# A change to a kernel

A Trainium2 kernel in raw Bass. Each change is traced through the code before it is run; then its result is given, and at the end why.

## The inputs

From the reference program:

~~~python
D_MODEL = 1024
BATCH = 1
SEQ = 1024
DEPTH = 2
CTX_LEN = 256
GRID_W = 64
N_MIXERS = 2
N_HEADS = 16
N_KV_HEADS = 4
HEAD_DIM = D_MODEL // N_HEADS
GROUP = N_HEADS // N_KV_HEADS
Q_WIDTH = N_HEADS * HEAD_DIM
KV_WIDTH = N_KV_HEADS * HEAD_DIM
WINDOW = 128
Q_BLOCK = 128
ROPE_BASE = 10000.0
AXIS_ROT = HEAD_DIM // 2
F_GROUPS = 4
N_EXPERTS = 64
TOP_K = 8
N_EXPERT_GROUPS = 8
TOPK_GROUPS = 4
EXPERT_FF = D_MODEL // 4
SHARED_FF = D_MODEL // 4
ROUTED_SCALE = 2.5
MOE_BLOCK = 128
N_ATTN_LAYERS = (DEPTH + N_MIXERS - 1) // N_MIXERS
N_FNET_LAYERS = DEPTH // N_MIXERS
DEEPNORM_ALPHA = (2.0 * DEPTH) ** 0.25
DEEPNORM_BETA = (8.0 * DEPTH) ** -0.25
LN_EPS = 1e-5
MOD_EPS = 1e-6
kernel_name = "hybrid_swa_fnet_moe_diffusion_trunk"
_drawn_inputs = setup_inputs
def setup_inputs(seed: int = 0) -> dict:
    key = jax.random.key(seed)
    ks = jax.random.split(key, 20)
    f32 = jnp.float32
    D = D_MODEL
    def nrm(k, shape, s):
        return jax.random.normal(k, shape, f32) * s
    qkv_col_scale = jnp.concatenate([jnp.ones((Q_WIDTH + KV_WIDTH,), f32),
                                     jnp.full((KV_WIDTH,), DEEPNORM_BETA, f32)])
    return {
        "x": nrm(ks[0], (BATCH, SEQ, D), 1.0),
        "c": nrm(ks[1], (BATCH, D), 1.0),
        "ctx": nrm(ks[2], (BATCH, CTX_LEN, D), 1.0),
        "c_ctx": nrm(ks[3], (D,), 1.0),
        "w_ada": nrm(ks[4], (DEPTH, D, 6 * D), D ** -0.5),
        "b_ada": nrm(ks[5], (DEPTH, 6 * D), 0.02),
        "ln_g": 1.0 + nrm(ks[6], (DEPTH, 2, D), 0.02),
        "ln_b": nrm(ks[7], (DEPTH, 2, D), 0.02),
        "attn_w_qkv": nrm(ks[8], (N_ATTN_LAYERS, D, Q_WIDTH + 2 * KV_WIDTH), D ** -0.5) * qkv_col_scale,
        "attn_w_o": nrm(ks[9], (N_ATTN_LAYERS, Q_WIDTH, D), Q_WIDTH ** -0.5 * DEEPNORM_BETA),
        "attn_sinks": nrm(ks[10], (N_ATTN_LAYERS, N_HEADS), 0.5),
        "fnet_w": nrm(ks[11], (N_FNET_LAYERS, D, D), D ** -0.5 * DEEPNORM_BETA),
        "router_w": nrm(ks[12], (DEPTH, D, N_EXPERTS), D ** -0.5),
        "router_bias": nrm(ks[13], (DEPTH, N_EXPERTS), 0.01),
        "exp_w_gate": nrm(ks[14], (DEPTH, N_EXPERTS, D, EXPERT_FF), D ** -0.5),
        "exp_w_up": nrm(ks[15], (DEPTH, N_EXPERTS, D, EXPERT_FF), D ** -0.5),
        "exp_w_down": nrm(ks[16], (DEPTH, N_EXPERTS, EXPERT_FF, D), EXPERT_FF ** -0.5 * DEEPNORM_BETA),
        "sh_w_gate": nrm(ks[17], (DEPTH, D, SHARED_FF), D ** -0.5),
        "sh_w_up": nrm(ks[18], (DEPTH, D, SHARED_FF), D ** -0.5),
        "sh_w_down": nrm(ks[19], (DEPTH, SHARED_FF, D), SHARED_FF ** -0.5 * DEEPNORM_BETA),
    }
def setup_inputs(seed=0):
    import zlib
    import numpy as np
    out = dict(_drawn_inputs(seed))
    spreads = {}
    factors = {'attn_sinks': 8.0}
    for name, (base, spread) in spreads.items():
        noise = np.random.default_rng([zlib.crc32(name.encode()), seed]).standard_normal(out[name].shape)
        drawn = base * np.exp(spread * noise) if base else spread * noise
        out[name] = __import__('jax').numpy.asarray(drawn.astype(out[name].dtype))
    for name, factor in factors.items():
        out[name] = (out[name] * factor).astype(out[name].dtype)
    return out
~~~

## The kernel

This version passes the check below. Parts that the changes do not touch are left out, as marked.

~~~python
from contextlib import ExitStack
import numpy as np
import concourse.bass as bass
from concourse import mybir
F32 = mybir.dt.float32
BF16 = mybir.dt.bfloat16
I32 = mybir.dt.int32
U32 = mybir.dt.uint32
ALU = mybir.AluOpType
ACT = mybir.ActivationFunctionType
AX = mybir.AxisListType.X
ds = bass.ds
P = 128
D = 1024
SEQ = 1024
CTX = 256
KT = D // P
NT = SEQ // P
# ... lines 19 to 23 left out
EXPERTS, TOP_K, GROUPS, TOP_GROUPS = 64, 8, 8, 4
# ... lines 25 to 33 left out
UNIT = 32
# ... lines 35 to 53 left out
    def __init__(self, eng, sem, base=0):
        self.eng, self.sem, self.base, self.n = eng, sem, base, 0
# ... lines 56 to 84 left out
    first, last = {}, {}
# ... lines 86 to 112 left out
    before = np.where(p[:, None] <= p[None, :], 0, gone)
    after = np.where(p[None, :] <= p[:, None], 0, gone)
# ... lines 115 to 135 left out
        turns, _, last = schedule(l)
# ... lines 137 to 156 left out
def trunk(nc, A, out):
# ... lines 158 to 164 left out
    with ExitStack() as whole:
# ... lines 166 to 173 left out
            def sem(name):
                made.append(nc.alloc_semaphore(name + tag))
                return made[-1]
# ... lines 177 to 183 left out
        sb, _, sem = pools(whole)
# ... lines 185 to 197 left out
        def fetch_early(sp, layer):
            if layer == 0:
                sp.dma_start(mod[:, 0:2 * D], acc_dram[:, 0]).then_inc(early_sum_in, 16)
            else:
                for j, name in enumerate(("ln_g", "ln_b")):
                    sp.dma_start(mod[:, j * D:(j + 1) * D], A[name][layer, 1:2].to_broadcast([P, D])).then_inc(early_ln_in, 16)
# ... lines 204 to 218 left out
        def normalise(dve, link, r, z, out, eps, n, mul=None, add=None, view=lambda a: a, tmp=None, before=None):
# ... lines 220 to 246 left out
        def project_qkv(kT, v, modc, mask, sink):
# ... lines 248 to 253 left out
            with ExitStack() as ctx:
# ... lines 255 to 308 left out
                def place(n):
                    i, rest = divmod(n, 2 * KT)
                    return ROUNDS[i] + divmod(rest, 2)
                with nc.Block(no_gpsimd_drain=True) as block:
                    @block.sync
                    def _(sp):
# ... lines 315 to 318 left out
                        def later_slice(n):
                            l, q, k, h = place(n)
# ... lines 321 to 326 left out
                        def keep_acc(n):
                            l, q, k, h = place(n)
# ... lines 329 to 350 left out
                        sp.dma_start(sink[:], A["attn_sinks"][0:1].to_broadcast([P, HEADS])).then_inc(first_in, 16)
# ... lines 352 to 375 left out
                    def _(dve):
# ... lines 377 to 383 left out
                        dve.tensor_copy(rows[:], silu[:].unsqueeze(3).to_broadcast([P, 2, KT, B])).then_inc(rows_done, 1)
# ... lines 385 to 405 left out
                        def rotate(s, t):
# ... lines 407 to 411 left out
                            cs = rope[:, t:t + 1, 0:HD].to_broadcast([P, n, HD])
# ... lines 413 to 417 left out
                            for half in range(2):
                                for b in range(2):
                                    last = dve.tensor_tensor(dst[:, :, half, b, :], src[:, :, half, 1 - b, :],
                                                             sn[:, :, half, b, :].to_broadcast([P, n, HD // 4]), ALU.mult)
                            link(last)
                            dve.tensor_tensor(t1[:, 0:QW], t1[:, 0:QW], t2[:, 0:QW], ALU.add)
                            twice = lambda b: b[:, QW:].rearrange("p (h d) -> p h d", d=HD).unsqueeze(2).to_broadcast([P, KV_HEADS, 2, HD])
                            dve.tensor_tensor(kr[:], twice(t1), twice(t2), ALU.add).then_inc(rope_done, 1)
                        def add_slices(s, half):
                            for n in range(begin[s, half], begin[s, half] + bursts[s, half]):
                                l, q, k, h = place(n)
# ... lines 429 to 447 left out
                        for s in range(N + 2):
# ... lines 449 to 462 left out
                            if 0 <= s - 1 < CT:
# ... lines 464 to 466 left out
                                dve.tensor_copy(kr[:], kk.unsqueeze(2).to_broadcast([P, KV_HEADS, 2, HD])).then_inc(rope_done, 1)
# ... lines 468 to 473 left out
                    def _(act):
# ... lines 475 to 477 left out
                        for n, i in enumerate((1, 0)):
                            act.activation(stage[:, i], acc[i], ACT.Copy).then_inc(staged, 1)
                        for n, to in enumerate((modc[:, 0:D], mod[:, 0:D])):
                            act.wait_ge(spread_mm, n + 1)
                            act.activation(to, flat2(psQ[:, 0:2]), ACT.Copy).then_inc(shift_done, 1)
                        def whole_rows(g):
                            act.wait_ge(sum_mm, g + 1)
                            act.activation(mod[:, (2 + g) * D:(3 + g) * D], psT[:].rearrange("p k c -> p (k c)"), ACT.Copy).then_inc(sum_done, 1)
                        for s in range(N + 2):
                            if 0 <= s - 1 < N:
# ... lines 488 to 490 left out
                                act.activation(v[:, slot], psQ[:, 2, KVW:], ACT.Copy)
                                after(act, rope_done, s - 1, 1)
                                act.activation(qk[:, QW:], psQ[:, 2, 0:KVW], ACT.Copy).then_inc(kv_done, 1)
                            if s < N:
                                act.wait_ge(uT_mm, s + 1)
                                after(act, mm_done, s, 1)
                                act.activation(uT[:], psT[:], ACT.Copy).then_inc(uT_done, 1)
                            if CT <= s - 1 < N:
                                act.activation(qk[:, 0:QW], psQ[:, 0:2].rearrange("p a b -> p (a b)"), ACT.Copy).then_inc(qk_done, 1)
                            if s >= N:
                                whole_rows(2 * (s - N))
                            if CT <= s - 2 < N:
# ... lines 503 to 505 left out
                                act.activation(qT[:], psqT[:], ACT.Copy).then_inc(qT_done, 1)
# ... lines 507 to 581 left out
        def attend(kT, v, w_o, oT, first_q, mask, sink):
# ... lines 583 to 587 left out
            with ExitStack() as ctx:
# ... lines 589 to 624 left out
                with nc.Block(no_gpsimd_drain=True) as block:
                    @block.sync
                    def _(sp):
# ... lines 628 to 636 left out
                        sp.dma_start(u_dram[DUMMY:, :].rearrange("p (h c) -> p h c", h=2),
                                     zero.unsqueeze(1).to_broadcast([P, 2, D // 2])).then_inc(zero_out, 16)
                        for l in range(DEPTH):
                            half = y_dram[l].rearrange("(n p j) (h c) -> j h p n c", p=P, j=2, h=2)
                            for h in range(2):
                                sp.dma_start(half[1, h], zero.unsqueeze(1).to_broadcast([P, YROWS // P, D // 2])).then_inc(zero_out, 16)
# ... lines 643 to 649 left out
                    def _(pool):
                        pool.memset(zero, 0.0).then_inc(zeroed, 1)
                        pool.wait_ge(zeroed, 1)
                        for n in range(2 * NT):
                            pool.wait_ge(den_done, n + 1)
                            at_least(pool, den_mm, n)
                            pool.tensor_copy(spread[:], den[:].rearrange("p (a i) -> p i a", a=2).unsqueeze(3).to_broadcast([P, 4, 2, HD])
# ... lines 657 to 716 left out
                    def _(act):
# ... lines 718 to 726 left out
                        def copy(p):
# ... lines 728 to 731 left out
                            act.activation(two[:, 512:2 * width(p)[1]], pair[p % 2][:, 512:2 * width(p)[1]], ACT.Copy).then_inc(copied_a, 1)
# ... lines 733 to 735 left out
                        def shares(n):
                            act.wait_ge(den_mm, n + 1)
                            at_least(act, o_done, n)
                            act.activation(share[:], psR[:], ACT.Copy).then_inc(share_done, 1)
# ... lines 740 to 828 left out
        def mix(layer, src, w, logits, place, moving, ids, skey, slots, small,
                hot, pad, idx, xg, own_sems, first_mm, yo_out, load_in, load_down, expert):
            with ExitStack() as ctx:
# ... lines 832 to 871 left out
                turns, _, _ = schedule(layer)
                hot_done, idx_own, idx_done = (own_sems[n] for n in ("hot_done", "idx_own", "idx_done"))
                gathered = gather_sems[layer]
                psT = ps("mixT", [P, KT, P])
                psY = ps("mixY", [P, 2, 512])
                psG = ps("mixG", [P, 2, FF])
                psR = ps("mixR", [P, 512])
                psD = ps("mixD", [P, 2, 512])
                psP, psC = psY[:, 0], psY[:, 1, 0:2 * E].rearrange("p (a e) -> p a e", a=2)
                psM = psY[:].rearrange("p a (t c) -> p (a t) c", c=P)
                lnp_in, sh_in, r_in, c_in = sem("lnp1_in"), sem("sh_w_in"), sem("r_in"), sem("c_in")
                own, hown, rown = sem("mix_own"), sem("sh_own"), sem("route_own")
                y_mm, u_done, wd_done = sem("y_mm"), sem("u2_done"), sem("sh_down_gated")
                uT_mm, uT_done, l_mm, l_done = (sem(n) for n in ("u2T_mm", "u2T_done", "l_mm", "l_done"))
                ut_done = sem("u2_blocks_done")
                g_mm, e_done, h_done = (sem(n) for n in ("g_mm", "sh_e_done", "sh_h_done"))
                hT_mm, hT_done, d_mm, yo_done = (sem(n) for n in ("hT_mm", "hT_done", "d_mm", "yo_done"))
                u_out = [sem(f"u_out{i}") for i in range(2)]
                sc_done, mask_done, cnt_mm, pos_mm, iota_done = (sem(n) for n in (
# ... lines 891 to 896 stand in the diff
                    def _(sp):
                        for j, name in enumerate(("ln_g", "ln_b")):
                            sp.dma_start(lnp[:, j], A[name][layer, 0:1].to_broadcast([P, D])).then_inc(lnp_in, 16)
                        sp.dma_start(wr[:], A["router_w"][layer].rearrange("(p k) n -> p k n", k=KT)).then_inc(sh_in, 16)
                        sp.dma_start(wgu[:, :, 0], A["sh_w_gate"][layer].rearrange("(p k) n -> p k n", k=KT)).then_inc(sh_in, 16)
                        sp.dma_start(wgu[:, :, 1], A["sh_w_up"][layer].rearrange("(p k) n -> p k n", k=KT)).then_inc(sh_in, 16)
                        sp.dma_start(wd[:], A["sh_w_down"][layer].rearrange("(p k) n -> p k n", k=FK)).then_inc(sh_in, 16)
                        sp.dma_start(bias[:], A["router_bias"][layer:layer + 1].to_broadcast([P, E])).then_inc(r_in, 16)
                        sp.dma_start(tri[:].bitcast(mybir.dt.uint16), A["tri"]).then_inc(r_in, 16)
                        sp.dma_start(slots[:], A["slots"]).then_inc(c_in, 16)
                        sp.dma_start(small[:], A["small"]).then_inc(c_in, 16)
                        for t in range(NT):
                            sp.wait_ge(u_done, t + 1)
                            sp.dma_start(u_dram[t * P:(t + 1) * P, :], u[:, t % 2]).then_inc(u_out[t % 2], 16)
                        for t in range(NT):
                            if t == NT - 1:
                                sp.wait_ge(ids_done, 1)
                                sp.wait_ge(y_mm, NT)
                                ex = expert(sp, ORDER[layer][0])
# ... lines 916 to 920 left out
                    def _(pool):
                        pool.iota(moving[:, :, :, 0], [[P, NT], [0, E]], base=0, channel_multiplier=0,
                                  allow_small_or_imprecise_dtypes=True)
                        pool.iota(moving[:, :, :, 1], [[0, NT], [0, E]], base=0, channel_multiplier=1,
                                  allow_small_or_imprecise_dtypes=True)
                        pool.iota(moving[:, :, :, 2], [[0, NT], [0, E]], base=1, channel_multiplier=0,
# ... lines 927 to 932 left out
                        pool.indirect_dma_start(out=xg[:, 0], out_offset=None, in_=u_dram,
                                                in_offset=bass.IndirectOffsetOnAxis(ap=idx[:, 0:1], axis=0)).then_inc(gathered[0], 16)
                    @block.vector
                    def _(dve):
                        tt, ts = dve.tensor_tensor, dve.tensor_scalar
# ... lines 938 to 952 left out
                        def hidden(t):
# ... lines 954 to 957 left out
                            link(tt(e[:], psG[:, 0], e[:], ALU.mult))
                            after(dve, hT_mm, t, 1)
                            tt(hid[:].rearrange("t (k p) -> t p k", k=FK), e[:].rearrange("t (p k) -> t p k", k=FK),
                               psG[:, 1].rearrange("t (p k) -> t p k", k=FK), ALU.mult).then_inc(h_done, 1)
                        dve.wait_ge(lnp_in, 32)
                        for t in range(NT):
                            norms(t)
                            if t == 1:
                                dve.wait_ge(sh_in, 64)
                                tt(wd[:], wd[:], gate2.unsqueeze(1).to_broadcast([P, FK, D]), ALU.mult).then_inc(wd_done, 1)
# ... lines 968 to 976 left out
                        tt(fold, ident[:, 0:E], ident[:, E:], ALU.add)
                        link(ts(sc, sc, 1.0, None, ALU.add))
                        link(dve.reciprocal(sc, sc))
                        link(tt(sel, sc, bias[:].unsqueeze(1).to_broadcast([P, NT, E]), ALU.add))
# ... lines 981 to 987 left out
                        link(tt(gs, t8[:, :, :, 0], t8[:, :, :, 1], ALU.add))
# ... lines 989 to 996 left out
                        link(tt(gm, gr, gs, ALU.is_equal))
                        link(ts(gm, gm, GONE, None, ALU.mult))
                        link(tt(sel.rearrange("p t (g e) -> p t g e", g=GROUPS), sel.rearrange("p t (g e) -> p t g e", g=GROUPS),
                                gm.unsqueeze(3).to_broadcast([P, NT, GROUPS, per]), ALU.add))
# ... lines 1001 to 1006 left out
                        link(tt(m, rep, sel, ALU.not_equal))
                        link(dve.tensor_copy(mb[:], m))
                        for t in range(NT):
                            ins = tt(cb[:, t + 1], cb[:, t], mb[:, t], ALU.add)
# ... lines 1011 to 1013 left out
                        link(tt(wt, sc, m, ALU.mult))
# ... lines 1015 to 1017 left out
                        link(tt(wt, wt, tot.unsqueeze(2).to_broadcast([P, NT, E]), ALU.mult))
# ... lines 1019 to 1021 left out
                        dve.wait_ge(cnt_mm, 1)
                        link(dve.scalar_tensor_tensor(out=key, in0=psC[:, 0], scalar=float(E), in1=slots[:, 0:E], op0=ALU.mult, op1=ALU.add))
                        link(tt(kd, key, fold, ALU.mult))
                        link(dve.tensor_reduce(keycol, kd, AX, ALU.add))
                        link(ts(gt, key, keycol, None, ALU.is_gt))
                        link(dve.tensor_reduce(rank, gt, AX, ALU.add))
                        link(tt(rank, rank, small[:, 4:5], ALU.add))
                        dve.tensor_copy(keys, keycol.to_broadcast([P, P]))
                        link(ts(perm, slots[:, 0:P], rank, None, ALU.is_equal))
                        dve.sem_inc(rank_done, 1)
                        dve.wait_ge(pos_mm, 1)
                        link(dve.scalar_tensor_tensor(out=pl, in0=psP.rearrange("p (t e) -> p t e", e=E), scalar=1.0, in1=m,
                                                      op0=ALU.add, op1=ALU.mult))
                        link(ts(pl, pl, -1.0, None, ALU.add))
                        dve.sem_inc(cat_done, 1)
                        hidden(NT - DEEP + 3)
                        dve.wait_ge(key_mm, 1)
                        dve.tensor_copy(skey[:], psC[:, 1])
                        link(dve.tensor_copy(ids[:], psC[:, 1]))
# ... lines 1041 to 1058 stand in the diff
                        link(dve.tensor_copy(moving[:, :, :, 5], rest))
                    @block.scalar
                    def _(act):
                        def move_u(t):
                            act.wait_ge(ut_done, t + 1)
                            after(act, g_mm, t, DEEP)
                            parts = ut.rearrange("p (k m r) -> p m k r", k=KT, m=P // UNIT)
                            for m in range(P // UNIT):
                                for a in range(P // UNIT):
                                    last = act.activation(uT[m * UNIT:(m + 1) * UNIT, t % DEEP, :, a * UNIT:(a + 1) * UNIT],
                                                          parts[a * UNIT:(a + 1) * UNIT, m], ACT.Copy)
                            last.then_inc(uT_done, 1)
                        def turn_u():
                            act.wait_ge(uT_mm, 1)
                            after(act, g_mm, LAST, DEEP)
                            act.activation(uT[:, LAST % DEEP], psT[:], ACT.Copy).then_inc(uT_done, 1)
                        def turn_h(t):
                            act.wait_ge(hT_mm, t + 1)
                            act.activation(hT[:, t], psR[:, 256:512], ACT.Copy).then_inc(hT_done, 1)
                        def keep(t):
                            act.wait_ge(l_mm, t + 1)
                            act.activation(logits[:, t], psR[:, 0:E], ACT.Copy).then_inc(l_done, 1)
# ... lines 1081 to 1084 left out
                        def store(t):
                            act.wait_ge(d_mm, t + 1)
                            at_least(act, yo_out[t % 2], t // 2 * 16)
                            act.activation(yo[t % 2], psD[:].rearrange("p a b -> p (a b)"), ACT.Copy).then_inc(yo_done, 1)
# ... lines 1089 to 1100 left out
                        keep(NT - 2)
                        store(1)
                        turn_u()
                        turn_h(a - 1)
                        store(2)
                        keep(NT - 1)
                        act.wait_ge(l_done, NT)
                        act.activation(sc, logits[:], ACT.Exp, scale=-1.0).then_inc(sc_done, 1)
                        gates(a)
                        store(3)
                        turn_h(a)
                        gates(a + 1)
                        store(4)
                        turn_h(a + 1)
                        gates(a + 2)
                        store(5)
                        turn_h(a + 2)
                        gates(a + 3)
                        store(6)
# ... lines 1120 to 1125 stand in the diff
                        def mixed(t):
                            if t >= 1:
                                pe.wait_ge(own, 9 * (t - 1) + 1)
                            for c in range(2):
                                for k in range(KT):
                                    last = pe.matmul(psY[:, c], src[:, k, t * P:(t + 1) * P], w[:, k, c * 512:(c + 1) * 512],
                                                     start=k == 0, stop=k == KT - 1)
                            last.then_inc(y_mm, 1)
                        def turn_u(t):
                            pe.wait_ge(u_done, t + 1)
                            for k in range(KT):
                                last = pe.transpose(psT[:, k], u[:, t % 2, k * P:(k + 1) * P], ident[:])
                            last.then_inc(uT_mm, 1)
                        def turn_h(t):
                            pe.wait_ge(h_done, t + 1)
                            at_least(pe, l_done, t + DEEP - 1 if t < NT - DEEP - 1 else t + DEEP if t < NT - DEEP else NT)
                            for k in range(FK):
                                last = pe.transpose(psR[:, 256 + k * P:256 + (k + 1) * P], hid[:, k * P:(k + 1) * P], ident[:])
                            last.then_inc(hT_mm, 1)
                        def gate_up(t):
                            after(pe, h_done, t, 1)
                            for k in range(KT):
                                last = pe.matmul(psG[:], uT[:, t % DEEP, k], wgu[:, k], start=k == 0, stop=k == KT - 1)
                            last.then_inc(g_mm, 1)
# ... lines 1150 to 1166 left out
                        for t in range(NT):
# ... lines 1168 to 1172 left out
                            if t >= DEEP:
                                gate_up(t - DEEP)
# ... lines 1175 to 1184 left out
                        gate_up(a)
                        down(3)
                        turn_h(a)
                        gate_up(a + 1)
                        down(4)
                        turn_h(a + 1)
                        gate_up(a + 2)
# ... lines 1192 to 1197 left out
                        gate_up(a + 3)
# ... lines 1199 to 1208 left out
                        for t in range(NT):
                            last = pe.matmul(psM[:, t], catT[:, t], perm, start=True, stop=True)
                        last.then_inc(ranked_mm, 1)
                        pe.wait_ge(iota_done, 1)
                        pe.wait_ge(hot_done, 1)
                        for t in range(NT):
                            for _, rr, p, n in pieces(turns[0]):
                                last = pe.matmul(psG[p:p + n, 0, 0:3], hot[:, 0, t, p:p + n], moving[:, t, rr, 0:3],
# ... lines 1217 to 1219 left out
        def experts(layer, place, moving, ids, skey, ring, slots, small, w_in, wd_in, load_in, load_down, expert, spent,
                    hot, pad, idx, xg, yo, own_sems, yo_out, early_sums, early_tiles, early_norm):
            gathered, added = gather_sems[layer], scatter_sems[layer]
# ... lines 1223 to 1227 left out
            with ExitStack() as ctx:
# ... lines 1229 to 1258 left out
                HAND, AHEAD, SPLIT, Q = 2, 4, 5, P // UNIT
# ... lines 1260 to 1262 left out
                    elif b >= HAND:
                        eng.wait_ge(blocks_done, b - HAND + 1)
                    elif b >= 0:
                        eng.wait_ge(X_mm, b + 1)
                def columns_ready(eng, b):
                    if isinstance(b, int) and HAND <= b < T:
                        eng.wait_ge(moved, b - HAND + 1)
                    else:
                        n = b + 1 if isinstance(b, int) and b < HAND else b - T + 1 + HAND
                        eng.wait_ge(xT_a, n)
                        eng.wait_ge(xT_d, n)
                def row(eng, g, c, hi):
                    return eng.value_load(table[0:1, ds(g * 4 + c, 1)], min_val=0, max_val=hi)
                def blocks(eng):
                    return eng.value_load(total[0:1, 0:1], min_val=1, max_val=BLOCKS - 1)
                with nc.Block(no_gpsimd_drain=True) as block:
                    @block.sync
                    def _(sp):
                        sp.dma_start(caps[:], A["caps"][layer:layer + 1].to_broadcast([P, E])).then_inc(caps_in, 16)
# ... lines 1282 to 1287 stand in the diff
                            ex = expert(sp, ORDER[layer][s])
                            sp.wait_ge(g_mm, last_turn[s - RING] + 1)
                            load_in(sp, ex, s % RING)
                            sp.wait_ge(d_mm, last_turn[s - RING] + 2)
                            load_down(sp, ex, s % RING)
                            if s == 40:
                                sp.wait_ge(yo_out[0], 16 * (NT // 2))
                                fetch_early(sp, layer)
                            if s == 24:
                                sp.wait_ge(rows_done, 1)
                                sp.dma_start(table_dram, rowi[:]).then_inc(rows_out, 16)
                                sp.wait_ge(rows_out, 16)
                                sp.dma_start(table[:], table_dram.rearrange("(o b) c -> o (b c)", o=1)).then_inc(table_in, 16)
                        sp.wait_ge(table_in, 16)
                        with sp.Fori(0, blocks(sp)) as i:
                            ex, free = row(sp, i, 2, E - 1), row(sp, i, 3, 1023)
                            sp.wait_ge(d_mm, free)
                            settle(sp, waited)
                            load_in(sp, ex, E % RING)
# ... lines 1307 to 1309 left out
                        if layer == 0:
                            for j, name in enumerate(("ln_g", "ln_b")):
                                sp.dma_start(early_norm[:, j], A[name][layer, 1:2].to_broadcast([P, D])).then_inc(norm_in, 16)
# ... lines 1313 to 1316 left out
                        sp.wait_ge(gathered[GP], (GB + 1 + n) * 16)
                        sp.sem_inc(all_added, 1)
                    @block.gpsimd
                    def _(pool):
                        pool.iota(ks[:], [[P, 8]], base=0, channel_multiplier=0,
                                  allow_small_or_imprecise_dtypes=True).then_inc(ks_done, 1)
                        def gather(b, par, lag):
# ... lines 1324 to 1327 left out
                            pool.indirect_dma_start(out=xg[:, par], out_offset=None, in_=u_dram,
                                                    in_offset=bass.IndirectOffsetOnAxis(ap=idx[:, par:par + 1], axis=0),
                                                    bounds_check=SEQ - 1, oob_is_err=False
                                                    ).then_inc(gathered[par], 16)
# ... lines 1332 to 1354 left out
                    def _(dve):
                        def onehot(b, par):
                            after(dve, idx_mm, b, 2)
                            for _, r, start, at, n in turns[b]:
                                last = dve.tensor_tensor(hot[:, par, :, at:at + n], place[:, :, r:r + 1].to_broadcast([P, NT, n]),
                                                         slots[:, start:start + n].unsqueeze(1).to_broadcast([P, NT, n]), ALU.is_equal)
                            last.then_inc(hot_done, 1)
                        def onehot_over(b, g, lag):
                            r, start = row(dve, g, 0, E - 1), row(dve, g, 1, SEQ)
                            after(dve, idx_mm, b, lag)
                            dve.tensor_tensor(hot[:, GP], place[:, :, ds(r, 1)].to_broadcast([P, NT, P]),
                                              slots[:, ds(start, P)].unsqueeze(1).to_broadcast([P, NT, P]),
                                              ALU.is_equal).then_inc(hot_done, 1)
                        def indices(b, par, lag):
                            link = Links(dve, idx_own, 2 if isinstance(b, int) and b == 0 else b * 4 + 1)
                            dve.wait_ge(idx_mm, b + 1)
                            rows_read(dve, b - lag)
                            link(dve.tensor_copy(pick[:], psI[:, 0:6]))
                            dve.tensor_reduce(w_all[:, ds(b, 1)], pick[:, 3:6], AX, ALU.add)
                            dve.tensor_reduce(pad[:, 0:1], pick[:, 0:2], AX, ALU.add)
                            link(dve.tensor_scalar(pad[:, 1:2], pick[:, 2:3], small[:, 1:2], small[:, 0:1], ALU.mult, ALU.add))
                            link(dve.tensor_tensor(idx_all[:, ds(b, 1)], pad[:, 0:1], pad[:, 1:2], ALU.add))
                            if isinstance(b, int) and b == 0:
                                return
                            link(dve.tensor_tensor(idx[:, par:par + 1], pad[:, 0:1], pad[:, 1:2], ALU.add))
                            assert link.n == 4
                            dve.sem_inc(idx_done, 1)
# ... lines 1382 to 1385 left out
                        def turn_blocks(b, par):
                            dve.wait_ge(gathered[par], 16 * (b // 2 + 1))
# ... lines 1388 to 1429 left out
                        def overflow():
                            link = Links(dve, gen_own)
                            tt, ts, stt = dve.tensor_tensor, dve.tensor_scalar, dve.scalar_tensor_tensor
# ... lines 1433 to 1435 left out
                            link(tt(over[:], skey[:], idf[:], ALU.subtract))
                            link(stt(out=over[:], in0=over[:], scalar=1.0 / E, in1=caps[:], op0=ALU.mult, op1=ALU.subtract))
                            link(tt(cmp8, over[:].unsqueeze(2).to_broadcast([P, E, 8]),
                                    ks[:].unsqueeze(1).to_broadcast([P, E, 8]), ALU.is_gt))
                            link(dve.tensor_reduce(nblk[:], cmp8, AX, ALU.add))
                            link(dve.memset(le[:], 0.0))
                            link(dve.tensor_tensor_scan(pend[:], nblk[:], le[:], 0.0, ALU.add, ALU.add))
                            link(ts(le[:], pend[:], small[:, 2:3], None, ALU.is_le))
                            link(tt(lep[:], le[:], pend[:], ALU.mult))
                            link(dve.tensor_reduce(rb[:], le[:], AX, ALU.add))
                            link(dve.tensor_reduce(kb[:], lep[:], AX, ALU.max))
                            link(tt(kb[:], small[:, 2:3], kb[:], ALU.subtract))
                            link(ts(sel[:], slots[:, 0:E], rb[:], None, ALU.is_equal))
                            link(tt(lep[:], sel[:], caps[:], ALU.mult))
                            link(dve.tensor_reduce(capb[:], lep[:], AX, ALU.add))
                            link(tt(lep[:], sel[:], idf[:], ALU.mult))
                            link(dve.tensor_reduce(rowf[:, 2:3], lep[:], AX, ALU.add))
                            link(ts(past[:], rb[:], float(E), float(SEQ), ALU.is_ge, ALU.mult))
                            link(stt(out=capb[:], in0=kb[:], scalar=float(P), in1=capb[:], op0=ALU.mult, op1=ALU.add))
                            link(tt(capb[:], capb[:], past[:], ALU.max))
                            link(ts(rowf[:, 1:2], capb[:], float(SEQ), None, ALU.min))
                            link(ts(rowf[:, 0:1], rb[:], float(E - 1), None, ALU.min))
                            link(dve.tensor_copy(rowf[:, 3:4], small[:, 5 + layer:6 + layer]))
                            link(dve.tensor_copy(rowi[:], rowf[:]))
                            link(ts(total[:], pend[0:1, E - 1:E], 1.0, None, ALU.max))
# ... lines 1461 to 1474 stand in the diff
                        for b in range(1, T):
                            par = b % 2
                            if b == 9:
                                overflow()
                            if b + AHEAD < T:
                                onehot(b + AHEAD, par)
                            elif b + AHEAD == T:
                                dve.wait_ge(table_in, 16)
                                onehot_over(T, 0, 2)
                            if b + 2 < T:
                                turn_blocks(b + 2, par)
                            hidden(b, par, 2)
                            if b + 1 == T:
                                rows(T, 1 - par, 2)
                            if b + AHEAD <= T:
                                indices(b + AHEAD, par, 2)
                            targets(b - 1, 1 - par, max(0, b - 2) * 16)
                            weigh(b - 1, 1 - par, max(0, b - 2) * 16)
                        targets(T - 1, 1 - GP, (T - 2) * 16)
                        weigh(T - 1, 1 - GP, (T - 2) * 16)
                        with dve.Fori(0, blocks(dve)) as i:
                            onehot_over(T + 1 + i, i + 1, 1)
                            hidden_over(T + i, i)
                            indices(T + 1 + i, GP, 1)
# ... lines 1499 to 1503 left out
                    def _(act):
                        def move(b, par):
# ... lines 1506 to 1508 left out
                            for m in range(Q):
                                for a in range(Q):
                                    last = act.activation(xT[m * UNIT:(m + 1) * UNIT, par, :, a * UNIT:(a + 1) * UNIT],
                                                          parts[a * UNIT:(a + 1) * UNIT, m], ACT.Copy)
                            last.then_inc(moved, 1)
                        def rows(b, par, lag):
                            rows_read(act, b)
                            after(act, g_mm, b, lag)
                            act.activation(xT[:, par, KT // 2:], psX[:, KT // 2:], ACT.Copy).then_inc(xT_a, 1)
# ... lines 1518 to 1521 left out
                        def turned(b):
                            act.wait_ge(H_mm, b + 1)
                            act.wait_ge(d_mm, b + 1)
                            act.activation(hT[:], psH[:, 0:FF], ACT.Copy).then_inc(hT_done, 1)
# ... lines 1526 to 1545 left out
                    def _(pe):
                        def index(b, par):
                            pe.wait_ge(hot_done, b + 1)
                            if b >= 1:
                                pe.wait_ge(idx_own, 3 if b == 1 else b * 4 - 2)
                            for t in range(NT):
                                for _, r, p, m in pieces(turns[b]):
                                    last = pe.matmul(psI[p:p + m, 0:6], hot[:, par, t, p:p + m], moving[:, t, r, :],
                                                     start=t == 0, stop=t == NT - 1)
                            last.then_inc(idx_mm, 1)
                        def index_over(b, g):
# ... lines 1557 to 1559 left out
                            for t in range(NT):
                                last = pe.matmul(psI[:, 0:6], hot[:, GP, t], moving[:, t, ds(r, 1), :].rearrange("p a c -> p (a c)"),
                                                 start=t == 0, stop=t == NT - 1)
                            last.then_inc(idx_mm, 1)
                        def turn_rows(b, par, landed_at):
                            pe.wait_ge(gathered[par], landed_at)
# ... lines 1566 to 1572 left out
                        def gate_up(b, par, some):
                            if some[0] == 0:
                                for s, _, _, _, _ in turns[b]:
                                    if first[s] == b:
                                        pe.wait_ge(w_in[s % RING], 32 * (s // RING + 1))
                                columns_ready(pe, b)
                                after(pe, h_done, b, 2)
                            for k in some:
                                for s, _, p, m in pieces(turns[b]):
                                    last = pe.matmul(psG[par][p:p + m], xT[:, par, k, p:p + m], ring[s % RING][:, 0:2, k * FF:(k + 1) * FF],
                                                     start=k == 0, stop=k == KT - 1)
                            if some[-1] == KT - 1:
                                last.then_inc(g_mm, 1)
# ... lines 1586 to 1609 left out
                            for c in range(2):
                                for k in range(FK):
                                    for s, _, p, m in pieces(turns[b]):
                                        last = pe.matmul(psD[p:p + m, c], hT[:, k * P + p:k * P + p + m],
                                                         ring[s % RING][:, 2, k * D + c * 512:k * D + (c + 1) * 512],
                                                         start=k == 0, stop=k == FK - 1)
                            last.then_inc(d_mm, 1)
                        def down_over(b, i):
                            pe.wait_ge(wd_in[E % RING], 16 * (E // RING + 1) + 16 * i)
                            pe.wait_ge(hT_done, b + 1)
                            pe.wait_ge(y_done, b)
                            for c, sem_c in enumerate((left_mm, d_mm)):
                                for k in range(FK):
                                    last = pe.matmul(psD[:, c], hT[:, k * P:(k + 1) * P],
                                                     ring[E % RING][:, 2, k * D + c * 512:k * D + (c + 1) * 512],
                                                     start=k == 0, stop=k == FK - 1)
                                last.then_inc(sem_c, 1)
                        pe.sem_inc(d_mm, 1)
                        index(0, 0)
# ... lines 1629 to 1637 stand in the diff
                            gate_up(b, par, range(SPLIT))
                            turn_hidden(b - 1, 1 - par)
                            gate_up(b, par, range(SPLIT, KT))
                            if b + 1 == T:
                                turn_rows(T, 1 - par, (T // 2 + 1) * 16)
                            if b + AHEAD < T:
                                index(b + AHEAD, par)
                            elif b + AHEAD == T:
                                pe.wait_ge(table_in, 16)
                                index_over(T, 0)
                            down(b - 1)
                        turn_hidden(T - 1, 1 - GP)
                        down(T - 1)
                        with pe.Fori(0, blocks(pe)) as i:
                            gate_up_over(T + i, i)
                            index_over(T + 1 + i, i + 1)
                            turn_hidden(T + i, GP)
                            down_over(T + i, i)
                            turn_rows(T + 1 + i, GP, (GB + 2 + i) * 16)
        def finish(layer, y, held):
            SLOTS, Z = 3, 3
            with ExitStack() as ctx:
# ... lines 1660 to 1670 left out
                with nc.Block(no_gpsimd_drain=True) as block:
# ... lines 1672 to 1724 left out
                    def _(act):
                        for t in range(NT):
# ... lines 1727 to 1729 left out
                            act.activation(dead[:, t % 2], zt, ACT.Copy, accum_out=sm[:, at]).then_inc(sum_own, 1)
                            act.wait_ge(sum_own, t + 1)
                            act.activation(nmean[:, at], sm[:, at], ACT.Copy, scale=-1.0 / D).then_inc(mean_done, 1)
# ... lines 1733 to 1742 left out
        def fourier(layer, fT, w_f, y, held, lnp):
# ... lines 1744 to 1749 left out
            with ExitStack() as ctx:
# ... lines 1751 to 1784 left out
                with nc.Block(no_gpsimd_drain=True) as block:
# ... lines 1786 to 1837 left out
                    def _(dve):
                        tt, stt = dve.tensor_tensor, dve.scalar_tensor_tensor
                        halved = ident[:].rearrange("p (r j) -> p r j", j=2)
                        tt(pairs[:], halved[:, :, 0], halved[:, :, 1], ALU.add).then_inc(paired, 1)
                        dve.wait_ge(ln_in, 32)
                        def fold(k):
# ... lines 1844 to 1846 left out
                            tt(pm[:, m], u[:, 2 * j % 3], u[:, (2 * j + 1) % 3], ALU.subtract if m else ALU.add).then_inc(folded, 1)
# ... lines 1848 to 1886 left out
                    def _(act):
                        def columns():
# ... lines 1889 to 1891 left out
                            act.activation(shiftL[:].rearrange("p (j c) -> p j c", j=2), at[:, 0:2], ACT.Copy, scale=float(SEQ))
                            act.activation(scaleT[:].rearrange("p (j c) -> p j c", j=2), at[:, 2:4], ACT.Identity, bias=ones[:, 0:1]).then_inc(col_done, 1)
                            act.wait_ge(col_done, 1)
                            for b in range(KT):
                                last = act.activation(featS[:, b], feat[:, b % 2], ACT.Copy, scale=scaleT[:, b:b + 1])
                            last.then_inc(col_done, 1)
                        def rows(q):
                            act.wait_ge(row_mm, q + 1)
                            if q == 0:
                                act.activation(first, rowacc[0], ACT.Copy).then_inc(staged, 1)
# ... lines 1902 to 1904 left out
                            else:
                                act.activation(stage[:, q - 1], rowacc[q], ACT.Copy).then_inc(staged, 1)
# ... lines 1907 to 1909 left out
                        def spread(q):
                            act.wait_ge(m_out, 32)
                            act.dma_start(mod[:, q * WIDE:(q + 1) * WIDE], row_dram[q - 1:q].to_broadcast([P, WIDE])).then_inc(m_in, 16)
                        def mean(i):
# ... lines 1914 to 1917 left out
                            act.activation(us, xs, ACT.Copy, accum_out=sm[:, at]).then_inc(u_own, 1)
                            act.wait_ge(u_own, 3 * i + 1)
                            act.activation(nmean[:, at], sm[:, at], ACT.Copy, scale=-1.0 / D).then_inc(u_own, 1)
                            act.wait_ge(u_own, 3 * i + 2)
                            act.activation(us, xs, ACT.Square, bias=nmean[:, at], accum_out=ss[:, at]).then_inc(u_asked, 1)
                        def normal(i):
                            at = slice(i, i + 1)
                            act.wait_ge(u_ready, i + 1)
                            act.activation(nb[:, at], nmean[:, at], ACT.Copy, scale=rstd[:, at]).then_inc(u_own, 1)
                            act.wait_ge(u_own, 3 * i + 3)
                            act.activation(u[:, i % 3], x[:, TURN[i]], ACT.Identity, scale=rstd[:, at], bias=nb[:, at]).then_inc(u_made, 1)
                        def turned(k):
                            act.wait_ge(T_mm, k + 1)
                            at_least(act, feat_mm, 2 * (k - 1))
                            act.activation(uT[k % 2], psT, ACT.Copy).then_inc(uT_done, 1)
                        def features(k):
                            for c in range(2):
                                act.wait_ge(feat_mm, 2 * k + c + 1)
                                act.activation(F[:, k, c * 512:(c + 1) * 512], psF[:, c], ACT.Copy).then_inc(F_done, 1)
# ... lines 1937 to 1960 left out
                        act.activation(ny[:, 0:512:2], ne[:, 0:FGW], ACT.Copy).then_inc(ny_done, 1)
                        act.activation(ny[:, 1:512:2], no, ACT.Copy).then_inc(ny_done, 1)
                        act.activation(ny[:, 512:SEQ:2], ne[:, FGW:0:-1], ACT.Copy).then_inc(ny_done, 1)
                        act.activation(ny[:, 513:SEQ:2], no[:, ::-1], ACT.Copy).then_inc(ny_done, 1)
                        for g in range(FG):
                            act.wait_ge(B_mm, g + 1)
                            at_least(act, used, g - 1)
                            act.activation(Bs[:, g % 2, :, 0:FGW], banks[:, 3 * (g % 2) + 2].rearrange("p (a k) -> p a k", a=2), ACT.Copy).then_inc(Bs_done, 1)
# ... lines 1969 to 2054 left out
        def moe(layer, src, w, logits, early_sums, early_tiles, early_norm=None):
            with ExitStack() as ctx:
                sb, _, sem = pools(ctx)
                place = sb("place", [P, NT, EXPERTS])
                moving = sb("moving", [P, NT, EXPERTS, 6], BF16)
# ... lines 2060 to 2063 left out
                hot = mod[:, 2 * D:3 * D].bitcast(BF16).rearrange("p (a t c) -> p a t c", a=2, t=NT)
# ... lines 2065 to 2084 left out
                mix(layer, src, w[:], logits, place, moving, ids, skey, slots, small,
                    hot, pad, idx, xg, own_sems, first_mm, yo_out, load_in, load_down, expert)
                more = sb("ring", [P, RING - 2, 3, KT * FF])
                ring += [more[:, i] for i in range(RING - 2)]
                experts(layer, place, moving, ids, skey, ring, slots, small, w_in, wd_in, load_in, load_down, expert, logits[:],
                        hot, pad, idx, xg, yo, own_sems, yo_out, early_sums, early_tiles, early_norm)
# ... lines 2091 to 2124 left out
~~~

## The check

Each version is built for the chip and then run in the instruction-level simulator with its race detector on. The run must end, and the outputs must be finite and agree with the reference within bounds. A version can fail by a data race, a semaphore race, a deadlock, NaN or inf, wrong values, a read of memory that it has not written, or a refusal by the build. The simulator fills memory that was never written with NaN and refuses most reads of bytes that still belong to an earlier tile.

## Change 1, to the kernel above

~~~diff
--- before.py
+++ after.py
@@ -891,6 +891,7 @@
                     "r_exp", "r_mask_done", "r_cnt_mm", "r_pos_mm", "r_iota"))
                 rank_done, key_mm, ids_done, cat_done, turn_mm, catT_done, ranked_mm = (sem(n) for n in (
                     "r_rank_done", "r_key_mm", "r_ids_done", "r_cat_done", "r_turn_mm", "r_catT_done", "r_ranked_mm"))
+                part_done = sem("r_weight_part_done")
                 GONE = -3.0e38
                 with nc.Block(no_gpsimd_drain=True) as block:
                     @block.sync
@@ -1041,18 +1042,18 @@
                         link(ts(ids[:], ids[:], E - 1, None, ALU.bitwise_and))
                         dve.sem_inc(ids_done, 1)
                         dve.wait_ge(ranked_mm, 1)
-                        link(dve.tensor_copy(place[:], psM[:, :, 0:E]))
                         for _, rr, begin, at, n in turns[0]:
-                            last = tt(hot[:, 0, :, at:at + n], place[:, :, rr:rr + 1].to_broadcast([P, NT, n]),
+                            last = tt(hot[:, 0, :, at:at + n], psM[:, :, rr:rr + 1].to_broadcast([P, NT, n]),
                                       slots[:, begin:begin + n].unsqueeze(1).to_broadcast([P, NT, n]), ALU.is_equal)
                         last.then_inc(hot_done, 1)
-                        dve.tensor_copy(moving[:, :, :, 3], psM[:, :, E:])
+                        dve.tensor_copy(place[:], psM[:, :, 0:E])
                         link0 = Links(dve, idx_own)
                         dve.wait_ge(first_mm, 1)
                         dve.tensor_reduce(pad[:, 0:1], psG[:, 0, 0:2], AX, ALU.add)
                         link0(ts(pad[:, 1:2], psG[:, 0, 2:3], small[:, 1:2], small[:, 0:1], ALU.mult, ALU.add))
                         link0(tt(idx[:, 0:1], pad[:, 0:1], pad[:, 1:2], ALU.add))
                         dve.sem_inc(idx_done, 1)
+                        dve.wait_ge(part_done, 1)
                         link(tt(rest, psM[:, :, E:], moving[:, :, :, 3], ALU.subtract))
                         link(dve.tensor_copy(moving[:, :, :, 4], rest))
                         link(tt(rest, rest, moving[:, :, :, 4], ALU.subtract))
@@ -1120,6 +1121,8 @@
                         act.wait_ge(turn_mm, 1)
                         act.activation(catT.rearrange("p t c -> p (t c)"), psT[:].rearrange("p t c -> p (t c)"), ACT.Copy).then_inc(catT_done, 1)
                         turn_h(a + 3)
+                        act.wait_ge(ranked_mm, 1)
+                        act.activation(moving[:, :, :, 3], psM[:, :, E:], ACT.Copy).then_inc(part_done, 1)
                         store(7)
                     @block.tensor
                     def _(pe):
@@ -1282,6 +1285,8 @@
                         sp.wait_ge(yo_out[1], 16 * (NT // 2))
                         for s in range(1, RING):
                             ex = expert(sp, ORDER[layer][s])
+                            if s == 2:
+                                sp.wait_ge(gathered[1], 16)
                             load_in(sp, ex, s)
                             load_down(sp, ex, s)
                         for s in range(RING, E):
@@ -1461,14 +1466,14 @@
                             dve.sem_inc(rows_done, 1)
                         onehot(1, 1)
                         indices(0, 0, 2)
+                        indices(1, 1, 2)
                         onehot(2, 0)
-                        indices(1, 1, 2)
                         rows(0, 0, 2)
                         indices(2, 0, 2)
                         onehot(3, 1)
+                        onehot(4, 0)
                         rows(1, 1, 2)
                         indices(3, 1, 2)
-                        onehot(4, 0)
                         turn_blocks(2, 0)
                         indices(4, 0, 2)
                         hidden(0, 0, 2)
@@ -1629,9 +1634,10 @@
                         index(1, 1)
                         turn_rows(0, 0, 16)
                         index(2, 0)
-                        gate_up(0, 0, range(KT))
+                        gate_up(0, 0, range(SPLIT))
+                        index(3, 1)
                         turn_rows(1, 1, 16)
-                        index(3, 1)
+                        gate_up(0, 0, range(SPLIT, KT))
                         index(4, 0)
                         for b in range(1, T):
                             par = b % 2
~~~

### Trace

1. Hunks in order.
- Hunk 1 makes the semaphore `part_done` in `mix`.
- Hunk 2 (DVE, `mix`) makes the first one-hot read `psM[:, :, rr:rr + 1]` instead of `place`. The `place` copy moves after `hot_done`, the DVE copy into `moving[..., 3]` goes, and `dve.wait_ge(part_done, 1)` comes before `rest`.
- Hunk 3 (ACT, `mix`) waits for `ranked_mm`, copies `psM[:, :, E:]` into `moving[..., 3]` and increments `part_done`.
- Hunk 4 (SP, `experts`) waits for `gathered[1] >= 16` at s = 2.
- Hunk 5 (DVE, `experts`) moves `indices(1, 1, 2)` before `onehot(2, 0)`, and `onehot(4, 0)` before `rows(1, 1, 2)`.
- Hunk 6 (PE) splits `gate_up(0, ...)` at SPLIT = 5, with `index(3, 1)` and `turn_rows(1, 1, 16)` between the parts.

2. Is the one-hot from PSUM legal and equal in value? `psM` is a view of `psY`, `[P, 2, 512]`, regrouped to 8 blocks of 128 columns. The operand `psM[:, :, rr:rr+1]` is `[P, NT, 1]` broadcast to n. The other operand, `slots`, is in SBUF, so the instruction has one PSUM tensor input, as the PSUM page requires. `place` was a plain copy of the same columns, so `is_equal` sees the same numbers. `dve.wait_ge(ranked_mm, 1)` stands above it. That closes the operand.

3. Who needs `place` early? Its printed readers are `onehot` and `onehot_over` in `experts`, after this block. The copy stays ahead of the linked instructions `rest` and `moving[..., 4]` on DVE. The removed `link(...)` takes one increment from the link's semaphore. The printed cross-engine wait of the form `9 * (t - 1) + 1` is on `own` for `norms`, and none printed depends on a late routing count. `idx_own` still receives its two `link0` increments, which `Links(dve, idx_own, 2 ...)` assumes.

4. Is `moving[..., 3]` complete before `rest` reads it? ACT attaches `part_done` to the activation itself, and DVE waits for 1. The first PE matmuls read only `moving[:, t, rr, 0:3]`, so ACT writes different bytes. The other columns are written by the iotas or later by DVE. The bf16 output is in SBUF and the input is in PSUM, both allowed on ACT. The data dependency closes.

5. Can the new ACT wait block? Before it, ACT has done `catT_done` and `turn_h(a + 3)`. PE's ranked matmuls use `catT` and `perm`, made earlier by ACT and DVE. Only `store(7)` follows on ACT. PE's lines 1199 to 1208 are left out, but `down(7)` needs `hT_done`, given before the new wait, and room in psD from `store(6)`, also before it. DVE's wait for `part_done` comes after `hot_done`, so `first_mm` does not depend on it in a circle. No cycle shows.

6. What orders ACT's read of `psM` against DVE's reads? `psY[:, 0]` is one 2 KiB bank with blocks t = 0..3, and `psY[:, 1]` is the next with t = 4..7. In every block DVE's one-hots and `place` copy read columns 0..63 and ACT's copy reads 64..127, which DVE's `rest` reads only after `part_done`. ACT's `psM[:, :, E:]` walks through both banks on all four quadrants. DVE's one-hots and `dve.tensor_copy(place[:], psM[:, :, 0:E])` walk through the same two banks and quadrants.

Both engines are released by the same event, `ranked_mm >= 1`. DVE waits for `part_done` only after the one-hots, the place copy and the index calculation. ACT waits for neither `hot_done` nor any later DVE increment. Nothing orders the two streams.

The Trainium skill's page on PSUM says that two engines on one bank and quadrant at once raise PSUM_COLLISION, ScalarE read against VectorE read included, even on disjoint columns, and that colliding readers mostly get wrong data. Disjoint columns therefore do not help.

7. Does timing keep them apart? DVE starts its first one-hot as soon as the ranked matmuls end. ACT has `turn_h(a + 3)` before its wait, which may already be finished because `hidden(NT - DEEP + 3)` precedes DVE's wait. ACT's copy is 8 × 64 = 512 elements per partition; the place copy is another 512, after the one-hots. The windows can readily overlap, and no line prevents it. Elsewhere the printed shared evacuations follow bank boundaries: `pair[p % 2][:, 512:...]`, and `psX[:, KT // 2:]` if psX is fp32 like `psY`. `turn_h` on PE also waits for `l_done` although its columns of `psR` differ from those `keep` reads. The new ACT copy has no such separation. This is a finding.

8. SP's `gathered[1] >= 16`: could it starve? gather(1) needs `indices(1)`, which needs `index(1, 1)`. PE issues that before any `gate_up`, hence before any `w_in` wait. It needs `hot_done` 2 and `idx_own` 3; `indices(0)` goes from 2 to 3 with its first link. The next gather into parity 1 follows `indices(3)`, whose `rows_read(dve, 1)` waits for X_mm 2, so gather(1) has landed by then. Neither a cycle nor an ambiguous count appears. The pool's own lines are left out.

9. DVE order in `experts`. `indices(1)`: idx_mm 2 needs nothing from `onehot(2)`; idx_own rises from 5 to 9. `index(2)` waits for 6, and `hot_done` 3 follows. `indices(2)` waits for idx_mm 3 and X_mm 1, and rises to 13. `onehot(3)` needs idx_mm 2. `onehot(4)` needs idx_mm 3, so `index(2)` has finished with `hot[:, 0]`. `index(3)` waits for 10 and hot_done 4, both before `rows(1)`. Then `indices(3)` rises from 13, and `index(4)` waits for 14 and hot_done 5. These agree.

10. PE split. k = 0..4 takes the waits through `some[0] == 0`, and k = 5..7 gives `g_mm`. `index(3)` writes psI and `turn_rows(1)` writes psX, so psG's accumulation bits stay untouched if these tensors have their own banks, whose declarations are left out. `turn_rows(1)` does not depend on g_mm 1 in the printed lines. The loop already interleaves `turn_hidden` at SPLIT. A middle trip and the last trip (b + 1 = T) are unchanged.

11. Weighing. Semaphore counts, values and progress all trace through. What remains is the unordered pair in step 6: ACT on `psM[:, :, E:]` against DVE on `psM[:, :, 0:E]`, in the same two banks. It comes in `mix`, before any reordered code in `experts`. The Trainium skill does not say whether the simulator reports a pair of reads, so a pass stays quite possible. The riskiest access would then be that same ACT copy, whose data is covered by `dve.wait_ge(part_done, 1)`. The forecast is a PSUM bank conflict.

Verdict before the run: it fails with a data race (chance of passing: 46 in 100).

### Result

The version failed with a data race.

~~~text
PsumBankConflict: PSUM bank conflict (core 0): Activation READ(mixY_7) and the earlier DVE READ(mixY_7) both use PSUM bank 2, partitions 0-31, and nothing orders them: the earlier instruction is DVE instruction #835 and engine Activation is only synchronized with DVE instructions through #833.
Prior Instruction I-5599 : DVE TensorCopy out=[dt.float32@place_6_set:[[512, 128], [1, 512]]] in=[dt.float32@mixY_7_set:[[1024, 128], [128, 8], [1, 64]]] 
Current Instruction I-5823 : ACT Activation wait:S[r_ranked_mm_7]>=1 out=[dt.bfloat16@moving_6_set+3:[[3072, 128], [6, 512]]] in=[dt.float32@mixY_7_set+64:[[1024, 128], [128, 8], [1, 64]], 0, 1, 0] func=ActivationFunctionType.Copy  update:S[r_weight_part_done_7]++1
~~~

## Trying a fix

Step 6 found this pair: I-5823 is ACT's `moving[:, :, :, 3]` copy, and I-5599, DVE #835, is the `place` copy; ACT is synchronized only through #833. ACT must wait for that copy: `part_done` can carry both handovers, and keeps the split.

~~~diff
--- before.py
+++ after.py
@@ -1047,5 +1047,5 @@
                                       slots[:, begin:begin + n].unsqueeze(1).to_broadcast([P, NT, n]), ALU.is_equal)
                         last.then_inc(hot_done, 1)
-                        dve.tensor_copy(place[:], psM[:, :, 0:E])
+                        dve.tensor_copy(place[:], psM[:, :, 0:E]).then_inc(part_done, 1)
                         link0 = Links(dve, idx_own)
                         dve.wait_ge(first_mm, 1)
@@ -1054,5 +1054,5 @@
                         link0(tt(idx[:, 0:1], pad[:, 0:1], pad[:, 1:2], ALU.add))
                         dve.sem_inc(idx_done, 1)
-                        dve.wait_ge(part_done, 1)
+                        dve.wait_ge(part_done, 2)
                         link(tt(rest, psM[:, :, E:], moving[:, :, :, 3], ALU.subtract))
                         link(dve.tensor_copy(moving[:, :, :, 4], rest))
@@ -1123,4 +1123,5 @@
                         turn_h(a + 3)
                         act.wait_ge(ranked_mm, 1)
+                        act.wait_ge(part_done, 1)
                         act.activation(moving[:, :, :, 3], psM[:, :, E:], ACT.Copy).then_inc(part_done, 1)
                         store(7)
~~~

DVE's one-hots and `place` copy now precede ACT's read, and `part_done` 2 holds `rest` until that read ends. DVE's work in between reads `psG`, not `psM`. ACT's increment follows its own wait for 1, so the shared count is unambiguous; no semaphore is added. The `place` copy waits for nothing that ACT does afterwards, so no cycle shows. What remains is a fault hidden in the reordered `experts` code, whose helpers are partly left out. Chance of passing: 83 in 100.

The patched version passed the check.

The run confirms that the pair is now ordered and that the reordered `experts` code passes with it, though no hunk was tested alone; the patched version was not run on a chip. The patch cures the fault. ACT keeps the copy into `moving[:, :, :, 3]`, and gives up its overlap with DVE's one-hots and `place` copy; it may still run beside DVE's index work on `psG`.

## Why change 1 failed

Two engines on one bank and quadrant need an order, even for two reads of disjoint columns. The rule comes from the Trainium skill's page on PSUM and from the message. In the kernel before the change, both copies were DVE's, so one engine's queue kept them apart.

On a chip an overlap raises `PSUM_COLLISION` and mostly returns wrong data to the readers. Whether these two overlap in time there is not run.

The trace in hindsight. The forecast was right, and step 6 decided it. Recounted: `idx_own` runs 2, 5, 9, 13; `index(2)`, `index(3)` and `index(4)` wait for 6, 10 and 14; each copy has 8 × 64 = 512 elements.

The result settles step 11's doubt whether the checker reports two reads: it does. Step 5 leans on left-out PE lines, step 8 on left-out pool lines, step 10 on left-out PSUM declarations and step 7 on an assumed fp32 `psX`. The patched version keeps those reorderings and ACT's copy, and passes, which supports steps 4, 5 and 8 to 10 in the simulator only.

To carry over. When a change moves one of several PSUM evacuations to another engine, compare banks and quadrants rather than columns, and look for a semaphore that orders the moved read against every other engine's accesses to that bank and quadrant, not only one that orders its output before the consumer.
